# A change to a kernel

A Trainium2 kernel in raw Bass. Each change is traced through the code before it is run; then its result is given, and at the end why.

## The inputs

From the reference program:

~~~python
D_MODEL = 1024
BATCH = 1
SEQ = 1024
DEPTH = 2
DEC_BATCH = 8
DEC_SEQ = 16
PAST_LEN = 1024
CHUNK = 64
Q_BLOCK = 128
N_A = DEPTH // 2
N_B = DEPTH - N_A
A_HEADS = D_MODEL // 128
A_HEAD_DIM = 64
A_V_DIM = 2 * A_HEAD_DIM
A_QK = A_HEADS * 2 * A_HEAD_DIM
A_V = A_HEADS * A_V_DIM
B_HEADS = D_MODEL // 64
B_HEAD_DIM = 64
B_QK = B_HEADS * B_HEAD_DIM
D_FF = 4 * D_MODEL
ROPE_THETA = 10000.0
EPS = 1e-6
NEG = -1e30
kernel_name = 'yoco_diffattn_fox_stream_step'
_drawn_inputs = setup_inputs
def setup_inputs(seed: int = 0) -> dict:
    key = jax.random.key(seed)
    ks = jax.random.split(key, 32)
    f32 = jnp.float32
    D = D_MODEL
    def nrm(k, shape, scale):
        return jax.random.normal(k, shape, f32) * scale
    x_prompt = nrm(ks[0], (BATCH, SEQ, D), 1.0)
    x_sample = nrm(ks[1], (DEC_BATCH, DEC_SEQ, D), 1.0)
    cache_a_k = nrm(ks[2], (N_A, DEC_BATCH, PAST_LEN, 2 * A_HEADS, A_HEAD_DIM), 1.0)
    cache_a_v = nrm(ks[3], (N_A, DEC_BATCH, PAST_LEN, A_HEADS, A_V_DIM), 1.0)
    cache_b_k = nrm(ks[4], (DEC_BATCH, PAST_LEN, B_HEADS, B_HEAD_DIM), 1.0)
    cache_b_v = nrm(ks[5], (DEC_BATCH, PAST_LEN, B_HEADS, B_HEAD_DIM), 1.0)
    cache_b_logf = jax.nn.log_sigmoid(
        jax.random.uniform(ks[6], (DEC_BATCH, PAST_LEN, B_HEADS), f32, 1.0, 5.0)
        + nrm(ks[7], (DEC_BATCH, PAST_LEN, B_HEADS), 1.0))
    norm_attn = 1.0 + nrm(ks[8], (DEPTH, D), 0.02)
    norm_mlp = 1.0 + nrm(ks[9], (DEPTH, D), 0.02)
    w_qkv_a = nrm(ks[10], (N_A, D, 2 * A_QK + A_V), D ** -0.5)
    lambda_q1 = nrm(ks[11], (N_A, A_HEAD_DIM), 0.1)
    lambda_k1 = nrm(ks[12], (N_A, A_HEAD_DIM), 0.1)
    lambda_q2 = nrm(ks[13], (N_A, A_HEAD_DIM), 0.1)
    lambda_k2 = nrm(ks[14], (N_A, A_HEAD_DIM), 0.1)
    subln_a = 1.0 + nrm(ks[15], (N_A, A_V_DIM), 0.02)
    w_o_a = nrm(ks[16], (N_A, A_V, D), A_V ** -0.5)
    norm_kv = 1.0 + nrm(ks[17], (D,), 0.02)
    w_kvf = nrm(ks[18], (D, 2 * B_QK + B_HEADS), D ** -0.5)
    b_f = jax.random.uniform(ks[19], (B_HEADS,), f32, 1.0, 5.0)
    w_q_b = nrm(ks[20], (N_B, D, B_QK), D ** -0.5)
    w_o_b = nrm(ks[21], (N_B, B_QK, D), B_QK ** -0.5)
    w_up = nrm(ks[22], (DEPTH, D, D_FF), D ** -0.5)
    w_down = nrm(ks[23], (DEPTH, D_FF, D), D_FF ** -0.5)
    norm_final = 1.0 + nrm(ks[24], (D,), 0.02)
    return {'x_prompt': x_prompt, 'x_sample': x_sample,
            'cache_a_k': cache_a_k, 'cache_a_v': cache_a_v,
            'cache_b_k': cache_b_k, 'cache_b_v': cache_b_v, 'cache_b_logf': cache_b_logf,
            'norm_attn': norm_attn, 'norm_mlp': norm_mlp, 'w_qkv_a': w_qkv_a,
            'lambda_q1': lambda_q1, 'lambda_k1': lambda_k1, 'lambda_q2': lambda_q2, 'lambda_k2': lambda_k2,
            'subln_a': subln_a, 'w_o_a': w_o_a, 'norm_kv': norm_kv, 'w_kvf': w_kvf, 'b_f': b_f,
            'w_q_b': w_q_b, 'w_o_b': w_o_b, 'w_up': w_up, 'w_down': w_down, 'norm_final': norm_final}
def setup_inputs(seed=0):
    import zlib
    import numpy as np
    out = dict(_drawn_inputs(seed))
    spreads = {}
    factors = {'subln_a': 3.915,
     'norm_kv': 22.489,
     'norm_final': 23.312,
     'norm_mlp': 4.727,
     'cache_b_k': 8.0,
     'cache_b_v': 8.0,
     'cache_b_logf': 8.0}
    for name, (base, spread) in spreads.items():
        noise = np.random.default_rng([zlib.crc32(name.encode()), seed]).standard_normal(out[name].shape)
        drawn = base * np.exp(spread * noise) if base else spread * noise
        out[name] = __import__('jax').numpy.asarray(drawn.astype(out[name].dtype))
    for name, factor in factors.items():
        out[name] = (out[name] * factor).astype(out[name].dtype)
    return out
~~~

## The kernel

This version passes the check below. Parts that the changes do not touch are left out, as marked.

~~~python
from contextlib import ExitStack
import numpy as np
import concourse.bass as bass
from concourse import mybir
F32 = mybir.dt.float32
F32R = mybir.dt.float32r
ALU = mybir.AluOpType
ACT = mybir.ActivationFunctionType
AX = mybir.AxisListType.X
P = 128
D = 1024
KT = D // P
SEQ = 1024
RT = SEQ // P + 1
# ... lines 15 to 23 left out
QS = 64.0 ** -0.5
HALF = 512
# ... lines 26 to 76 left out
        self.ident = self.const[:, C_IDENT:C_IDENT + P]
# ... lines 78 to 88 left out
def scope(core, ctx, tag):
    nc = core.nc
    def sb(name, shape, dt=F32):
        return ctx.enter_context(nc.sbuf_tensor(f"{tag}_{name}", shape, dt))
    def ps(name, shape):
        return ctx.enter_context(nc.psum_tensor(f"{tag}_{name}", shape, F32))
    def sem(name):
        s = nc.alloc_semaphore(name=f"{tag}_{name}")
        core.sems.append(s)
        return s
    return sb, ps, sem
def start_phase(nc, core, x_prompt, x_sample, table, lams):
    with ExitStack() as ctx:
        sb, ps, sem = scope(core, ctx, "st")
# ... lines 103 to 106 left out
        s_load, s_dot, s_exp, s_v = sem("load"), sem("dot"), sem("exp"), sem("v")
        block = ctx.enter_context(nc.Block())
        @block.sync
        def _(sp):
# ... lines 111 to 117 left out
        def _(act):
# ... lines 119 to 121 left out
        def _(dve):
            dve.wait_ge(s_load, 16 * (5 + RT))
            for i in range(2):
                if i:
                    dve.wait_ge(s_dot, 1)
                dve.tensor_tensor_reduce(prod[:], lv[:, 2 * i, :], lv[:, 2 * i + 1, :], 1.0, 0.0,
                                         ALU.mult, ALU.add, dots[:, i:i + 1]).then_inc(s_dot, 1)
            dve.wait_ge(s_exp, 1)
            dve.tensor_tensor(core.neglam[:], ex[:, 1:2], ex[:, 0:1], ALU.subtract).then_inc(s_v, 1)
# ... lines 131 to 133 left out
            dve.tensor_scalar(core.lamcol[:], core.const[:, C_LAM + 1:C_LAM + 2], core.neglam[:, 0:1], -1.0,
                              ALU.mult, ALU.mult).then_inc(s_v, 1)
# ... lines 136 to 138 left out
class Norm:
    def __init__(self, core, sb, ps, sem, kind, gain, src):
        self.core, self.kind, self.gain_src, self.src = core, kind, gain, src
# ... lines 142 to 149 left out
        self.bank = [ps(f"nt{i}", [P, 4, P]) for i in range(2)]
        self.s_pre, self.s_root = sem("pre"), sem("root")
        self.s_gain, self.s_sq, self.s_rs = sem("gain"), sem("sumsq"), sem("rstd")
        self.s_x = [sem("x0"), sem("x1")]
        self.s_xn, self.s_tp, self.s_hi, self.s_lo = sem("xn"), sem("xT"), sem("xhi"), sem("xlo")
    def sync(self, sp):
# ... lines 156 to 160 left out
        if k != "rms":
            for r in range(RT):
                if r >= 2:
                    sp.wait_ge(self.s_tp, 2 * (r - 1))
                sp.dma_start(self.xn[:, r % 2, :], self.src[r * P:(r + 1) * P, :]).then_inc(self.s_x[r % 2], 16)
    def scalar(self, act):
        core = self.core
# ... lines 168 to 176 left out
        def highs(r):
            for g in range(2):
                act.wait_ge(self.s_tp, 2 * r + g + 1)
                act.activation(self.hi[:, 4 * g:4 * g + 4, r * P:(r + 1) * P], self.bank[g][:],
                               ACT.Copy).then_inc(self.s_hi, 1)
# ... lines 182 to 191 left out
    def vector(self, dve):
        core, k = self.core, self.kind
# ... lines 194 to 199 left out
        def lows(r):
            for g in range(2):
                dve.wait_ge(self.s_hi, 2 * r + g + 1)
                hi = self.hi[:, 4 * g:4 * g + 4, r * P:(r + 1) * P]
                dve.tensor_tensor(self.lo[:, 4 * g:4 * g + 4, r * P:(r + 1) * P], self.bank[g][:],
                                  hi.bitcast(F32), ALU.subtract).then_inc(self.s_lo, 1)
# ... lines 206 to 209 left out
        for r in range(RT):
            if k != "plain":
# ... lines 212 to 226 left out
                if k == "rms":
                    dve.scalar_tensor_tensor(x, core.h[:, r, :], self.rstd[:, r, 0:1],
                                             self.gain[:], ALU.mult, ALU.mult).then_inc(self.s_xn, 1)
                else:
                    own(dve.tensor_tensor(xh, xh, self.rstd[:, r, :].unsqueeze(2).to_broadcast([P, 8, P]), ALU.mult))
                    dve.tensor_tensor(xh, xh, self.gain[:].unsqueeze(1).to_broadcast([P, 8, P]),
                                      ALU.mult).then_inc(self.s_xn, 1)
# ... lines 234 to 254 left out
def dense_phase(nc, core, tag, kind, gain, src, pieces, forget=None):
    with ExitStack() as ctx:
        sb, ps, sem = scope(core, ctx, tag)
        norm = Norm(core, sb, ps, sem, kind, gain, src)
# ... lines 259 to 270 left out
        s_raw, s_whi, s_wlo, s_mm, s_ev = sem("raw"), sem("whi"), sem("wlo"), sem("mm"), sem("ev")
        s_rot = sem("rot")
        s_st = [sem("store0"), sem("store1")]
        if forget:
# ... lines 275 to 280 left out
            s_fl, s_fw, s_fm, s_fv, s_fa, s_fo = sem("fl"), sem("fw"), sem("fm"), sem("fv"), sem("fa"), sem("fo")
# ... lines 282 to 284 left out
        def _(sp):
# ... lines 286 to 289 left out
            for i, (w, c0, _, _) in enumerate(pieces):
                wv = w[:, c0:c0 + HALF].rearrange("(k p) n -> p k n", p=P)
# ... lines 292 to 296 left out
        def _(pool):
            if forget:
# ... lines 299 to 301 left out
                pool.tensor_tensor(flo[:], fraw[:], fhi[:].bitcast(F32), ALU.subtract).then_inc(s_fw, 1)
            for i in range(len(pieces)):
                for q in range(2):
# ... lines 305 to 311 left out
                    pool.tensor_tensor(wlo[:, i % 2, 4 * q:4 * q + 4, :], raw[:], hi.bitcast(F32),
                                       ALU.subtract).then_inc(s_wlo, 1)
        @block.tensor
        def _(pe):
# ... lines 316 to 336 left out
        def _(dve):
            norm.vector(dve)
            nrot = 0
            if forget:
# ... lines 341 to 344 left out
                dve.tensor_scalar(u[:], z[:], -1.0, None, ALU.mult).then_inc(s_fv, 1)
# ... lines 346 to 356 left out
                dve.tensor_tensor(t[:], t[:], e[:], ALU.mult).then_inc(s_fv, 1)
                dve.reciprocal(m[:], u[:]).then_inc(s_fv, 1)
                dve.wait_ge(s_fv, 10)
                dve.tensor_tensor(t[:], t[:], m[:], ALU.mult).then_inc(s_fv, 1)
                dve.tensor_scalar(z[:], z[:], 0.0, None, ALU.min).then_inc(s_fv, 1)
                dve.wait_ge(s_fv, 12)
                dve.tensor_tensor(z[:], z[:], t[:], ALU.subtract).then_inc(s_fv, 1)
            for i, (_, c0, do, dst) in enumerate(pieces):
                for r in range(RT):
# ... lines 366 to 368 left out
                    if do == "add":
                        hc = core.h[:, r, dst:dst + HALF]
# ... lines 371 to 384 left out
                    dve.tensor_tensor(tcv, v, cos, ALU.mult).then_inc(s_rot, 1)
                    dve.tensor_tensor(tsv, v, sin, ALU.mult).then_inc(s_rot, 1)
# ... lines 387 to 389 left out
                    dve.tensor_tensor(ov[:, :, 0, :], tcv[:, :, 0, :], tsv[:, :, 1, :], ALU.subtract).then_inc(s_rot, 1)
# ... lines 391 to 394 left out
        def _(act):
# ... lines 396 to 404 left out
            if stores:
                for i, (_, _, do, dst) in enumerate(pieces):
                    prompt, sample, d0 = dst
                    for r in range(RT):
                        n = i * RT + r
                        act.wait_ge(s_ev, n + 1)
                        act.dma_start(rows_of(prompt, sample, r)[:, d0:d0 + HALF],
# ... lines 412 to 416 left out
def mlp_phase(nc, core, tag, gain, w_up, w_down):
    with ExitStack() as ctx:
        sb, ps, sem = scope(core, ctx, tag)
        norm = Norm(core, sb, ps, sem, "rms", gain, None)
        NF, RG = FC // P, 3
# ... lines 422 to 427 left out
        ups = [ps(f"up{i}", [P, HALF]) for i in range(3)]
        dns = [ps(f"dn{i}", [P, HALF]) for i in range(3)]
        s_ur, s_dr, s_uh, s_ul, s_dh, s_dl = (sem(x) for x in ("ur", "dr", "uh", "ul", "dh", "dl"))
        s_um, s_ue, s_sq, s_hh, s_hl, s_dm, s_de = (sem(x) for x in ("um", "ue", "sq", "hh", "hl", "dm", "de"))
        block = ctx.enter_context(nc.Block())
        NU, ND = NF * RG, RT * 2
        STEPS = DFF // FC
        @block.sync
        def _(sp):
# ... lines 437 to 443 left out
        def _(pool):
            pool.sem_inc(s_ul, 1)
            pool.sem_inc(s_dl, 1)
            with pool.Fori(0, STEPS) as i:
                pool.wait_ge(s_uh, i + 1)
                pool.tensor_tensor(up_lo[:], up_raw[:], up_hi[:].bitcast(F32), ALU.subtract).then_inc(s_ul, 1)
                pool.wait_ge(s_dh, i + 1)
                pool.tensor_tensor(dn_lo[:], dn_raw[:], dn_hi[:].bitcast(F32), ALU.subtract).then_inc(s_dl, 1)
        @block.tensor
        def _(pe):
# ... lines 454 to 459 left out
            with pe.Fori(0, STEPS) as i:
                pe.wait_ge(s_ul, i + 2)
                for g in range(RG):
                    for f in range(NF):
                        n = g * NF + f
                        pe.wait_ge(s_hl, i * NU + n + 1)
# ... lines 466 to 471 left out
                for r in range(RT):
                    if r % 3 == 0:
                        pe.wait_ge(s_hl, i * NU + NF * (r // 3 + 1) + 3)
                    for c in range(2):
                        n = 2 * r + c
                        pe.wait_ge(s_de, i * ND + n + 1)
                        for f in range(NF):
                            x = [v[:, f, r * P:(r + 1) * P] for v in (hid_hi, hid_lo)]
                            w = [v[:, f, c * HALF:(c + 1) * HALF] for v in (dn_hi, dn_lo)]
# ... lines 481 to 483 left out
        def _(act):
            norm.scalar(act)
            act.sem_inc(s_sq, 2)
            def up_high(i):
                act.wait_ge(s_ur, i * 16 + 16)
                act.wait_ge(s_um, i * NU + 1)
                act.activation(up_hi[:], up_raw[:], ACT.Copy).then_inc(s_uh, 1)
            def step(i):
                act.wait_ge(s_dr, i * 16 + 16)
                act.wait_ge(s_dm, i * ND + 1)
                act.activation(dn_hi[:], dn_raw[:], ACT.Copy).then_inc(s_dh, 1)
                for n in range(NU):
                    g, f = n // NF, n % NF
                    act.wait_ge(s_um, i * NU + n + 2)
                    act.wait_ge(s_sq, i * NU + n + 1)
                    act.activation(rl[:, n % 2, :], ups[n % 3][:, 0:GW], ACT.Relu).then_inc(s_ue, 1)
                    act.wait_ge(s_sq, i * NU + n + 3)
                    act.activation(hid_hi[:, f, g * GW:(g + 1) * GW], sq[:, n % 2, :], ACT.Copy).then_inc(s_hh, 1)
# ... lines 502 to 507 left out
        def _(dve):
            norm.vector(dve)
            with dve.Fori(0, STEPS) as i:
                def square(n):
                    dve.wait_ge(s_ue, i * NU + n + 1)
                    dve.tensor_tensor(sq[:, n % 2, :], rl[:, n % 2, :], rl[:, n % 2, :], ALU.mult).then_inc(s_sq, 1)
                def low(n):
                    g, f = n // NF, n % NF
                    dve.wait_ge(s_hh, i * NU + n + 1)
                    hi = hid_hi[:, f, g * GW:(g + 1) * GW].bitcast(F32)
                    dve.tensor_tensor(hid_lo[:, f, g * GW:(g + 1) * GW], sq[:, n % 2, :], hi,
                                      ALU.subtract).then_inc(s_hl, 1)
                for n in range(NU):
                    square(n)
                    low(n)
                for n in range(ND):
                    r, c = n // 2, n % 2
                    hc = core.h[:, r, c * HALF:(c + 1) * HALF]
                    dve.wait_ge(s_dm, i * ND + n + 2)
                    dve.tensor_tensor(hc, hc, dns[n % 3][:], ALU.add).then_inc(s_de, 1)
def prompt_attention(nc, core, tag, fox, q_rows, k_rows, v_rows, logf, cum, o_rows):
    with ExitStack() as ctx:
        sb, ps, sem = scope(core, ctx, tag)
        QT, PAIRS, TURNS = SEQ // P, 8, 4
        NM = 2 if fox else 1
        kd, qd = sb("k_dup", [P, QT, 2, 2, 64]), sb("q_dup", [P, QT, 2, 2, 64])
        vr = sb("v_rows", [P, 2, QT, P])
        khi, klo = sb("kT_hi", [P, 2, 2, SEQ], F32R), sb("kT_lo", [P, 2, 2, SEQ], F32R)
        q2 = sb("qT", [P, 2, 2, SEQ], F32R)
        pr = sb("probs", [P, 2, 2, SEQ])
        wT = sb("wT", [P, 2, NM, SEQ])
        ost = sb("o_rows", [P, 2, QT, P])
        nmx, dsum, rinv, fac = (sb(n, [P, 2 * QT]) for n in ("neg_max", "row_sum", "inv_sum", "factor"))
# ... lines 541 to 547 stand in the diff
        if fox:
            q2b = sb("qT_aux", [P, 2, 2, SEQ], F32R)
            lf, c = sb("logf", [P, QT, 16]), sb("cum", [16, SEQ])
            cp = sb("cum_parts", [16, 4, SEQ], F32R)
            s_lf, s_cv, s_cd, s_qb = sem("lf"), sem("cv"), sem("cd"), sem("qb")
            s_ax = [sem("ax0"), sem("ax1")]
        block = ctx.enter_context(nc.Block())
        tiles = [QT - 1 - s % QT for s in range(2 * QT)]
# ... lines 556 to 585 stand in the diff
            j %= 8
            return j < 4, j % 4 // 2, 4 * (j % 2)
        @block.sync
        def _(sp):
            def load_k(p):
                v = k_rows[0:SEQ, bass.ts(p, P)].rearrange("(t p) e -> p t e", p=P)
                for m in range(2):
                    for dup in range(2):
                        sp.dma_start(kd[:, :, m, dup, :], v[:, :, m * 64:m * 64 + 64]).then_inc(s_kd, 16)
            def load_q(p):
                v = q_rows[0:SEQ, bass.ts(p, P)].rearrange("(t p) e -> p t e", p=P)
                for m in range(2):
                    for dup in range(2):
                        sp.dma_start(qd[:, :, m, dup, :], v[:, :, m * 64:m * 64 + 64]).then_inc(s_qd, 16)
            def load_v(p, par):
                sp.dma_start(vr[:, par], v_rows[0:SEQ, bass.ts(p, P)].rearrange(
                    "(t p) e -> p t e", p=P)).then_inc(s_vd[par], 16)
            def load_c(p, par):
                v = cum[bass.ds(p * 2, 2)]
                sp.dma_start(klo[64:66, par].bitcast(F32), v[:, 0:2, :].rearrange("m r k -> r m k")).then_inc(s_ax[par], 16)
                sp.dma_start(q2b[66:68, par].bitcast(F32), v[:, 2:4, :].rearrange("m r k -> r m k")).then_inc(s_ax[par], 16)
            if fox:
                sp.dma_start(lf[:], logf.rearrange("(r p) h -> p r h", p=P)).then_inc(s_lf, 16)
            load_k(0)
            load_q(0)
            load_v(0, 0)
            load_v(1, 1)
            if fox:
                sp.wait_ge(s_cv, 11)
                sp.dma_start(cum[:], cp[:].bitcast(F32)).then_inc(s_cd, 16)
# ... lines 616 to 632 stand in the diff
                        load_c(p, par)
                    sp.wait_ge(s_pv, it * (2 * QT * NM) + QT * NM * (par + 1))
                    load_v(p, par)
        @block.gpsimd
        def _(pool):
            pool.tensor_copy(ident_r[:], core.ident).then_inc(s_c, 1)
# ... lines 639 to 645 stand in the diff
                pool.sem_inc(s_of, 1)
            with pool.Fori(0, TURNS - 1) as it:
                store(it, 0)
                store(it, 1)
            store(TURNS - 1, 0)
# ... lines 651 to 680 stand in the diff
                n = (t + 1) * P
                pe.wait_ge(s_e, it * 32 + (2 * s + m + 1))
                for k0 in range(0, n, HALF):
                    w = min(HALF, n - k0)
                    last = k0 + w == n
                    out = S[m][:, k0 // HALF, 0:w]
                    pe.matmul(out, q2[:, par, m, t * P:(t + 1) * P], khi[:, par, m, k0:k0 + w],
                              start=True, stop=False)
                    ins = pe.matmul(out, (q2b if fox else q2)[:, par, m, t * P:(t + 1) * P],
                                    klo[:, par, m, k0:k0 + w], start=False, stop=True)
                    if last:
                        ins = pe.matmul(out[:, w - P:w], ident_r[:], mask_r[:], start=False, stop=True,
                                        skip_group_check=True)
                ins.then_inc(s_s, 1)
            def weights(turn, s, m):
                n0, it = turn.w[s, m], turn.it
                if fox:
                    pe.wait_ge(s_e, it * 32 + (2 * s + m + 3))
                else:
                    pe.wait_ge(s_w, it * (2 * QT) + (s + 1))
                for x, (k0, cnt) in enumerate(groups[s]):
                    b = (n0 + x) % 2
                    pe.wait_ge(s_te[b], turn.fills(n0 + x) + 1)
                    for y in range(cnt):
                        ins = pe.transpose(T[b][:, y * P:(y + 1) * P], pr[:, s % 2, m, (k0 + y) * P:(k0 + y + 1) * P],
                                           core.ident)
                    ins.then_inc(s_t, 1)
            def values(turn, s, m):
                t, par, it = tiles[s], s // QT, turn.it
                if m == 0:
                    pe.wait_ge(s_oe, it * (2 * QT) + (s + 1))
# ... lines 712 to 718 stand in the diff
                        v = vr[:, par, k, 64 * m:64 * m + 64] if fox else vr[:, par, k, :]
                        ins = pe.matmul(out, wT[:, s % 2, m, k * P:(k + 1) * P], v, start=k == 0, stop=k == t)
                ins.then_inc(s_pv, 1)
            def run(turn):
                for s in range(2 * QT):
# ... lines 724 to 731 stand in the diff
                            weights(turn, s, m if fox else 0)
# ... lines 733 to 773 stand in the diff
                if mine(n):
                    eng.wait_ge(s_t, turn.units(n) + 1)
                    copy(wT[:, s % 2, m, k0 * P:(k0 + cnt) * P], T[n % 2][:, 0:cnt * P]).then_inc(s_te[n % 2], 1)
        @block.scalar
        def _(act):
            def exp(turn, s, m):
                n, col = (tiles[s % (2 * QT)] + 1) * P, 2 * (s % QT) + m
                act.wait_ge(s_nm, turn.it * 32 + (2 * s + m + 1))
                act.activation(pr[:, s % 2, m, 0:n], S[m][:].rearrange("p a b -> p (a b)")[:, 0:n], ACT.Exp,
                               bias=nmx[:, col:col + 1], accum_out=dsum[:, col:col + 1]).then_inc(s_e, 1)
            def copy(o, x):
                return act.activation(o, x, ACT.Copy)
# ... lines 786 to 799 stand in the diff
                run(Turn(it))
            run(Turn(TURNS - 1, last=True))
        @block.vector
        def _(dve):
            if fox:
                k_one, q_one = (core.const[64:P, C_AUX + x:C_AUX + x + 1].to_broadcast([64, 4 * SEQ]) for x in range(2))
                dve.tensor_copy(klo[64:P].rearrange("p a b c -> p (a b c)"), k_one).then_inc(s_c, 1)
                dve.tensor_copy(q2b[64:P].rearrange("p a b c -> p (a b c)"), q_one).then_inc(s_c, 1)
            def cumulate():
                zero = pr[0:16, 0, 0, :]
                dve.memset(zero, 0.0).then_inc(s_cv, 1)
                dve.wait_ge(s_cv, 2)
                dve.tensor_copy(c[:], S[0][0:16, :, :].rearrange("p a b -> p (a b)")).then_inc(s_cv, 1)
                dve.wait_ge(s_cv, 3)
# ... lines 814 to 817 left out
                dve.tensor_tensor(cp[:, 3, :], c[:], cp[:, 2, :].bitcast(F32), ALU.subtract).then_inc(s_cv, 1)
                dve.wait_ge(s_cv, 6)
                dve.tensor_scalar(cp[:, 0, :], cp[:, 2, :].bitcast(F32), -1.0, None, ALU.mult).then_inc(s_cv, 1)
                dve.tensor_scalar(cp[:, 1, :], cp[:, 3, :].bitcast(F32), -1.0, None, ALU.mult).then_inc(s_cv, 1)
# ... lines 822 to 824 left out
            def maximum(turn, s, m):
                n, col = (tiles[s % (2 * QT)] + 1) * P, 2 * (s % QT) + m
# ... lines 827 to 829 left out
            def combine(turn, s):
                d = s % QT
                dve.wait_ge(s_e, turn.it * 32 + (2 * s + 4))
                dve.reciprocal(rinv[:, 2 * d:2 * d + 2], dsum[:, 2 * d:2 * d + 2]).then_inc(s_f, 1)
                if fox:
                    return
                n = (tiles[s] + 1) * P
                dve.wait_ge(s_f, turn.it * (4 * QT) + (2 * s + 1))
                dve.tensor_scalar(fac[:, d:d + 1], dsum[:, 2 * d:2 * d + 1], rinv[:, 2 * d + 1:2 * d + 2],
                                  core.neglam[:, 0:1], ALU.mult, ALU.mult).then_inc(s_f, 1)
                dve.wait_ge(s_f, turn.it * (4 * QT) + (2 * s + 2))
                dve.scalar_tensor_tensor(pr[:, s % 2, 0, 0:n], pr[:, s % 2, 1, 0:n], fac[:, d:d + 1],
                                         pr[:, s % 2, 0, 0:n], ALU.mult, ALU.add).then_inc(s_w, 1)
            def outputs(turn, s):
                t, d, par, it = tiles[s], s % QT, s // QT, turn.it
                dve.wait_ge(s_pv, it * (2 * QT * NM) + (s + 1) * NM)
                if d == 0:
                    dve.wait_ge(s_of, it * 2 + (par + 1))
# ... lines 848 to 868 stand in the diff
                        outputs(turn, s - 1)
                outputs(turn, 2 * QT - 1)
# ... lines 871 to 877 stand in the diff
                run(Turn(it))
            run(Turn(TURNS - 1, last=True))
def decode_attention(nc, core, tag, fox, q_rows, k_new, v_new, k_cache, v_cache, logf_new, logf_cache, cum, o_rows):
    with ExitStack() as ctx:
        sb, ps, sem = scope(core, ctx, tag)
        KR = VR = 4
        kr, vr = sb("k_tiles", [P, KR, D]), sb("v_tiles", [P, VR, D])
        nr, vn = sb("new_rows", [P, 2, D]), sb("v_new", [P, D])
        nT = sb("new_T", [P, 2, KT, P])
        qbd = sb("q_diag", [P, KT, 32])
        kT = sb("kT", [P, 2, KT, P])
        sc = sb("scores", [P, 2, NKEY])
        pr = sb("probs", [P, 2, NKEY])
# ... lines 891 to 894 left out
        KB = [ps(f"kb{x}", [P, 4, P]) for x in range(2)]
        SB = [ps(f"sb{x}", [P, 2, 2, P]) for x in range(2)]
        PB = [ps(f"pb{x}", [P, 2, 2, P]) for x in range(2)]
        OB = [ps(f"ob{x}", [P, P]) for x in range(2)]
        s_new, s_nt, s_ne, s_qb, s_ktr, s_qk, s_sm, s_mx, s_nm, s_e, s_cf, s_ptr, s_pv, s_oe, s_sel, s_st = (
            sem(x) for x in ("new", "nt", "ne", "qb", "ktr", "qk", "sm", "mx", "nm", "exp", "cf", "ptr", "pv", "oe",
                             "sel", "st"))
        s_kd, s_vd = [sem(f"kd{x}") for x in range(KR)], [sem(f"vd{x}") for x in range(VR)]
        s_ke, s_se, s_pe = ([sem(f"{n}{x}") for x in range(2)] for n in ("ke", "se", "pe"))
        s_oo = sem("oo")
        if fox:
# ... lines 906 to 912 left out
            s_lf, s_ct, s_cv, s_cd = sem("lf"), sem("ct"), sem("cv"), sem("cd")
        block = ctx.enter_context(nc.Block())
        W0 = C_WIN[1] if fox else C_WIN[0]
        SU, PU = (3, 2), (4, 3)
        @block.sync
        def _(sp):
            sp.dma_start(nr[:, 0, :], q_rows).then_inc(s_new, 16)
            sp.dma_start(nr[:, 1, :], k_new).then_inc(s_new, 16)
            if fox:
# ... lines 922 to 948 left out
        def _(pool):
# ... lines 950 to 952 left out
            with pool.Fori(0, NB) as b:
                pool.wait_ge(s_sm, b + 1)
                for m in range(2):
                    rows = slice(64 * m, 64 * m + 64)
                    pool.tensor_copy(qbd[rows, :, 16 * m:16 * m + 16], nT[rows, 0, :, bass.ts(b, NQ)]).then_inc(s_qb, 1)
        @block.tensor
        def _(pe):
            for s, n in ((s_ktr, 2 * KR), (s_qk, 2), (s_pv, VR + 1), (s_sm, 1), (s_e, 1),
                         (s_sel, 1), (s_ptr, 1), (s_cf, 1), (s_ke[0], 1), (s_ke[1], 1), (s_se[0], 1),
                         (s_se[1], 1), (s_pe[0], 1), (s_pe[1], 1), (s_oe, 1), (s_oo, 1)):
                pe.sem_inc(s, n)
            pe.wait_ge(s_new, 32)
            for x in range(2):
                for g in range(2):
                    if x:
                        pe.wait_ge(s_ne, g + 1)
                    for c_ in range(4):
                        ins = pe.transpose(KB[g][:, c_, :], nr[:, x, (4 * g + c_) * P:(4 * g + c_ + 1) * P], core.ident)
                    ins.then_inc(s_nt, 1)
            if fox:
                pe.wait_ge(s_lf, 160)
                for t in range(CT):
                    ins = pe.transpose(SB[t // 4][:].rearrange("p a b c -> p (a b c)")[:, (t % 4) * P:(t % 4 + 1) * P],
                                       lf[:, t, :], core.ident)
# ... lines 977 to 983 left out
            def keys(b, t):
                pe.wait_ge(s_kd[t % KR], b * 32 + 16 * (t // KR + 1))
                for g in range(2):
                    pe.wait_ge(s_ke[g], b * CT + t + 1)
                    for c_ in range(4):
                        ins = pe.transpose(KB[g][:, c_, :], kr[:, t % KR, (4 * g + c_) * P:(4 * g + c_ + 1) * P],
                                           core.ident)
                    ins.then_inc(s_ktr, 1)
            def scores(b, t):
                pair = t // 2
                bank, use = pair % 2, pair // 2
                if t % 2 == 0:
                    pe.wait_ge(s_se[bank], b * SU[bank] + use + 1)
                if t == 0:
                    pe.wait_ge(s_qb, b * 2 + 3)
                if t < CT:
                    for g in range(2):
                        pe.wait_ge(s_ke[g], b * CT + t + 2)
                for g in range(2):
                    out = SB[bank][:, t % 2, g, :]
                    for j in range(4):
                        k = kT[:, t % 2, 4 * g + j, :] if t < CT else nT[:, 1, 4 * g + j, :]
                        ins = pe.matmul(out[32 * j:32 * j + 32, :], qbd[:, 4 * g + j, :], k,
                                        start=True, stop=not fox and t < CT, skip_group_check=True)
                    if t == CT:
                        ins = pe.matmul(out, core.ident, core.const[:, bass.ds(b * -16 + (W0 + 112), P)],
                                        start=False, stop=not fox, skip_group_check=True)
                    if fox:
                        ins = pe.matmul(out, hs[:, g, :], cb[:, bass.ds(b, 1), t * P:(t + 1) * P].rearrange(
                            "h a k -> h (a k)"), start=False, stop=True, skip_group_check=True)
                ins.then_inc(s_qk if t < CT else s_sm, 1)
            def probs(b, pair):
                bank, use = pair % 2, pair // 2
                pe.wait_ge(s_pe[bank], b * PU[bank] + use + 1)
                if pair == 0:
                    pe.wait_ge(s_e, b * 2 + 3)
                for t in range(2 * pair, min(2 * pair + 2, CT + 1)):
                    for g in range(2):
                        ins = pe.transpose(PB[bank][:, t % 2, g, :], pr[:, g, t * P:(t + 1) * P], core.ident)
                ins.then_inc(s_ptr, 1)
            def values(b, t):
                pair = t // 2
                if t == 0:
                    pe.wait_ge(s_oe, b + 1)
# ... lines 1028 to 1032 left out
                for g in range(2):
                    for j in range(4):
                        cols = slice((4 * g + j) * P, (4 * g + j + 1) * P)
                        v = vr[:, t % VR, cols] if t < CT else vn[:, cols]
# ... lines 1037 to 1039 left out
            def select(b):
                pe.wait_ge(s_oe, b + 2)
                for g in range(2):
                    out = PB[g][:].rearrange("p a b c -> p (a b c)")
                    pe.wait_ge(s_pe[g], b * PU[g] + PU[g])
                    for j in range(4):
                        if fox:
# ... lines 1047 to 1056 left out
            def stream(bs, bv):
                if bs is not None:
                    keys(bs, 0)
                if bv is not None:
                    probs(bv, 0)
                for t in range(CT + 1):
                    if bs is not None:
                        if t + 1 < CT:
                            keys(bs, t + 1)
                        scores(bs, t)
# ... lines 1067 to 1076 left out
        def evacuation(eng, copy, half):
            other = 1 - half
            def keys(b, t):
                eng.wait_ge(s_ktr, b * 16 + (2 * t + half + 1 + 2 * KR))
                eng.wait_ge(s_qk, b * CT + t + 1)
                copy(kT[:, t % 2, 4 * half:4 * half + 4, :], KB[half][:]).then_inc(s_ke[half], 1)
            def scores(b, pair):
                if pair % 2 != half:
                    return
                n = 2 if pair < CT // 2 else 1
                if n == 2:
                    eng.wait_ge(s_qk, b * CT + 2 * pair + 2 + 2)
                else:
                    eng.wait_ge(s_sm, b + 2)
                if pair < 2:
                    eng.wait_ge(s_e, b * 2 + 1)
                dst = sc[:, :, 2 * pair * P:(2 * pair + n) * P].rearrange("p g (t k) -> p t g k", t=n)
                for x in range(n):
                    ins = copy(dst[:, x], SB[half][:, x])
                ins.then_inc(s_se[half], 1)
            def probs(b, pair):
# ... lines 1098 to 1100 left out
                eng.wait_ge(s_ptr, b * 5 + pair + 2)
                if pair < 2:
                    eng.wait_ge(s_pv, b * (CT + 1) + VR + 1)
                copy(pT[:, 2 * pair:2 * pair + n], PB[other][:, 0:n]).then_inc(s_pe[other], 1)
            def selected(b):
                eng.wait_ge(s_sel, b * 2 + other + 2)
                eng.wait_ge(s_st, b * 16 + 16)
                copy(oo[:, other * HALF:(other + 1) * HALF],
                     PB[other][:].rearrange("p a b c -> p (a b c)")[0:16, :]).then_inc(s_pe[other], 1)
            def stream(bs, bv, outputs):
                if bs is not None:
                    keys(bs, 0)
                if bv is not None:
                    probs(bv, 0)
                for t in range(CT + 1):
                    if bs is not None:
                        if t + 1 < CT:
                            keys(bs, t + 1)
                        if t % 2 == 1 or t == CT:
                            scores(bs, t // 2)
# ... lines 1121 to 1127 left out
        def _(act):
            def copy(o, x):
                return act.activation(o, x, ACT.Copy)
            def outputs(b):
# ... lines 1132 to 1136 left out
                ins.then_inc(s_oe, 1)
            def exps(b):
                for g in range(2):
# ... lines 1140 to 1142 left out
                    act.activation(pr[:, g, :], sc[:, g, :], ACT.Exp, bias=nmx[:, g:g + 1], scale=QS,
                                   accum_out=ds[:, g:g + 1]).then_inc(s_e, 1)
# ... lines 1145 to 1164 left out
        def _(dve):
            if fox:
                dve.memset(zero[:], 0.0).then_inc(s_cv, 1)
                dve.wait_ge(s_lf, 160)
                dve.tensor_tensor(lbd[:].rearrange("p (b h) -> p b h", h=16),
                                  lfn[:].unsqueeze(1).to_broadcast([P, NB, 16]),
                                  core.const[:, C_STREAM:C_STREAM + NB].unsqueeze(2).to_broadcast([P, NB, 16]),
                                  ALU.mult).then_inc(s_cv, 1)
                dve.wait_ge(s_ct, 1)
                for x in range(2):
                    dve.wait_ge(s_cv, 2 + x)
                    src = SB[x][:].rearrange("p a b c -> p (a b c)")
                    dve.tensor_tensor_scan(ca[:, x * HALF:(x + 1) * HALF], src, zero[:, 0:HALF],
                                           ca[:, HALF - 1:HALF] if x else 0.0, ALU.add, ALU.add).then_inc(s_cv, 1)
# ... lines 1179 to 1184 left out
                dve.tensor_scalar(ca[:, 0:PAST], ca[:, 0:PAST], mx[:, 0:1], -1.0 / QS, ALU.subtract,
                                  ALU.mult).then_inc(s_cv, 1)
                dve.wait_ge(s_cv, 7)
                dve.scalar_tensor_tensor(ca[:, PAST:NKEY].rearrange("p (b q) -> p b q", q=NQ),
                                         cn[:].unsqueeze(1).to_broadcast([P, NB, NQ]), -1.0 / QS,
                                         core.const[:, C_STREAM:C_STREAM + NB].unsqueeze(2).to_broadcast([P, NB, NQ]),
                                         ALU.mult, ALU.mult).then_inc(s_cv, 1)
            def maxima(b):
# ... lines 1193 to 1196 left out
                for g in range(2):
                    dve.wait_ge(s_mx, b * 2 + g + 1)
                    dve.tensor_scalar(nmx[:, g:g + 1], mx[:, g:g + 1], -QS, None, ALU.mult).then_inc(s_nm, 1)
            def coefficients(b):
                dve.wait_ge(s_e, b * 2 + 3)
                dve.wait_ge(s_oe, b + 1)
                dve.reciprocal(coef[:], ds[:]).then_inc(s_cf, 2 if fox else 1)
                if not fox:
                    dve.wait_ge(s_cf, b * 2 + 2)
                    dve.tensor_scalar(coef[:], coef[:], core.lamcol[:, 0:1], None, ALU.mult).then_inc(s_cf, 1)
# ... lines 1207 to 1215 left out
def final_phase(nc, core, gain, y_prompt, y_sample):
    with ExitStack() as ctx:
        sb, ps, sem = scope(core, ctx, "fin")
        g, sq, y = sb("gain", [P, D]), sb("sq", [P, 2, D]), sb("y", [P, 2, D])
        ss, rs = sb("ss", [P, RT]), sb("rs", [P, RT])
        s_g, s_ss, s_v, s_y, s_rt = sem("g"), sem("ss"), sem("v"), sem("y"), sem("rt")
        s_o = [sem("o0"), sem("o1")]
        block = ctx.enter_context(nc.Block())
        @block.sync
        def _(sp):
# ... lines 1226 to 1232 left out
        def _(act):
# ... lines 1234 to 1241 left out
        def _(dve):
            dve.wait_ge(s_g, 16)
            for r in range(RT):
                dve.wait_ge(s_ss, r + 1)
                dve.tensor_scalar(rs[:, r:r + 1], ss[:, r:r + 1], 1.0 / D, EPS, ALU.mult, ALU.add).then_inc(s_v, 1)
# ... lines 1247 to 1251 left out
                dve.scalar_tensor_tensor(y[:, r % 2, :], core.h[:, r, :], rs[:, r:r + 1], g[:], ALU.mult,
                                         ALU.mult).then_inc(s_y, 1)
# ... lines 1254 to 1274 left out
        core = Core(nc, ctx, a["head_sel"])
# ... lines 1276 to 1339 left out
~~~

## The check

Each version is built for the chip and then run in the instruction-level simulator with its race detector on. The run must end, and the outputs must be finite and agree with the reference within bounds. A version can fail by a data race, a semaphore race, a deadlock, NaN or inf, wrong values, a read of memory that it has not written, or a refusal by the build. The simulator fills memory that was never written with NaN and refuses most reads of bytes that still belong to an earlier tile. The race detector takes semaphore waits and drains, with what follows from them, as order. Queue order serves between TensorE's matmuls and transposes, except in the row-tile case below; on another engine it does not order a compute instruction's write after an earlier compute instruction's read, whatever the distance. It also counts as data races, when nothing orders them, two engines on one PSUM bank and 32-partition quadrant, reads included; two matmuls from different row tiles of one tiling mode into one bank and quadrant; and two Pool instructions in which different Q7 cores both read or both write the same 16 partitions, the cores being counted from each operand's start partition. A wait on an engine's compute instruction covers its earlier compute instructions. Most reads of SBUF or PSUM bytes last written under another tensor's name are refused, padding included.

## Change 1, to the kernel above

~~~diff
--- before.py
+++ after.py
@@ -541,7 +541,9 @@
         ident_r, mask_r = sb("ident_r", [P, P], F32R), sb("mask_r", [P, P], F32R)
         S = [ps(f"s{m}", [P, 2, HALF]) for m in range(2)]
         T = [ps(f"t{b}", [P, HALF]) for b in range(2)]
-        O = [ps(f"o{b}", [P, P]) for b in range(2)]
+        K = ps("kq", [P, HALF])
+        O = ps("o", [P, P])
+        s_kt, s_ke = sem("kt"), sem("ke")
         s_kd, s_qd, s_t, s_kh, s_s, s_nm, s_e, s_f, s_w, s_pv, s_oe, s_of, s_c = (
             sem(x) for x in ("kd", "qd", "t", "kh", "s", "nm", "exp", "fac", "w", "pv", "oe", "of", "c"))
         s_vd, s_te, s_od = ([sem(f"{n}{b}") for b in range(2)] for n in ("vd", "te", "od"))
@@ -556,30 +558,22 @@
         groups = [[(k, min(4, t + 1 - k)) for k in range(0, t + 1, 4)] for t in tiles]
         kq_steps = [[8 * (s // QT) + j for j in ((6, 7) if s % QT == 6 else (s % QT,) if s % QT < 6 else ())]
                     for s in range(2 * QT)]
-        def turn_units(last):
-            w, kq, n = {}, {}, 0
-            for s in range(2 * QT):
-                for m in range(2):
-                    if m:
-                        for j in kq_steps[s] if not (last and s >= QT) else []:
-                            kq[j] = n
-                            n += 1
-                    if m or fox:
-                        w[s, m if fox else 0] = n
-                        n += len(groups[s])
-            return w, kq, n
-        W_U, KQ_U, NU = turn_units(False)
-        W_L, KQ_L, _ = turn_units(True)
+        w_units, NU = {}, 0
+        for s in range(2 * QT):
+            for m in range(NM):
+                w_units[s, m] = NU
+                NU += len(groups[s])
         class Turn:
             def __init__(self, it, last=False):
                 self.it, self.last = it, last
-                self.w, self.kq = (W_L, KQ_L) if last else (W_U, KQ_U)
+                self.w = w_units
             def units(self, n):
-                return self.it * NU + (8 + n)
+                return self.it * NU + n
             def fills(self, n):
-                return self.it * (NU // 2) + (4 + n // 2)
-            def kq_of(self, s):
-                return [(j, self.kq[j]) for j in kq_steps[s] if j in self.kq]
+                return self.it * (NU // 2) + n // 2
+            def kq_of(self, s, m):
+                units = [] if self.last and s >= QT else kq_steps[s]
+                return units[-1:] if m else units[:-1]
             def has_next(self, s):
                 return not (self.last and s == 2 * QT - 1)
         def kq_parts(j):
@@ -616,17 +610,16 @@
                 sp.wait_ge(s_cd, 16)
                 load_c(0, 0)
                 load_c(1, 1)
-            sp.wait_ge(s_t, 4)
+            sp.wait_ge(s_kt, 4)
             load_k(1)
-            sp.wait_ge(s_t, 8)
+            sp.wait_ge(s_kt, 8)
             load_q(1)
             with sp.Fori(0, TURNS - 1) as it:
-                turn = Turn(it)
                 for par in range(2):
                     p = it * 2 + (2 + par)
-                    sp.wait_ge(s_t, turn.units(KQ_U[8 * par + 3] + 1))
+                    sp.wait_ge(s_kt, it * 16 + (8 * par + 12))
                     load_k(p)
-                    sp.wait_ge(s_t, turn.units(KQ_U[8 * par + 7] + 1))
+                    sp.wait_ge(s_kt, it * 16 + (8 * par + 16))
                     load_q(p)
                     if fox:
                         sp.wait_ge(s_s, it * 32 + 16 * (par + 1))
@@ -639,7 +632,7 @@
             m0 = C_TRI if fox else C_BLK
             pool.tensor_copy(mask_r[:], core.const[:, m0:m0 + P]).then_inc(s_c, 1)
             def store(it, par):
-                pool.wait_ge(s_oe, it * (2 * QT) + (QT * (par + 1) + 2))
+                pool.wait_ge(s_oe, it * (2 * QT) + (QT * (par + 1) + 1))
                 pool.dma_start(o_rows[0:SEQ, bass.ts(it * 2 + par, P)].rearrange("(t p) e -> p t e", p=P),
                                ost[:, par]).then_inc(s_od[par], 16)
                 pool.wait_ge(s_od[par], it * 16 + 16)
@@ -651,30 +644,28 @@
             store(TURNS - 1, 1)
         @block.tensor
         def _(pe):
-            for s, n in ((s_te[0], 1), (s_te[1], 1), (s_e, 2), (s_oe, 2), (s_of, 2)):
+            for s, n in ((s_te[0], 1), (s_te[1], 1), (s_ke, 1), (s_e, 2), (s_oe, 1), (s_of, 2)):
                 pe.sem_inc(s, n)
             if fox:
                 pe.wait_ge(s_lf, 16)
                 for t in range(QT):
                     ins = pe.transpose(S[0][0:16, t // 4, (t % 4) * P:(t % 4 + 1) * P], lf[:, t, :], core.ident)
                 ins.then_inc(s_cv, 1)
-            def kq_unit(j, n, fills, loaded):
+            def kq_unit(j, done, loaded):
                 keys, m, t0 = kq_parts(j)
                 src = kd if keys else qd
                 if j % 4 == 0:
                     pe.wait_ge(s_kd if keys else s_qd, loaded)
-                pe.wait_ge(s_te[n % 2], fills + 1)
+                pe.wait_ge(s_ke, done + 1)
                 for x in range(4):
-                    ins = pe.transpose(T[n % 2][:, x * P:(x + 1) * P],
-                                       src[:, t0 + x, m].rearrange("p a e -> p (a e)"), core.ident)
-                ins.then_inc(s_t, 1)
+                    ins = pe.transpose(K[:, x * P:(x + 1) * P], src[:, t0 + x, m].rearrange("p a e -> p (a e)"),
+                                       core.ident)
+                ins.then_inc(s_kt, 1)
             def scores(turn, s, m):
                 t, par = tiles[s % (2 * QT)], s // QT % 2
                 it = turn.it
                 if s % QT == 0 and m == 0:
-                    n = turn.kq[8 * (s // QT) - 1]
-                    for x in (n - 1, n):
-                        pe.wait_ge(s_te[x % 2], turn.fills(x) + 2)
+                    pe.wait_ge(s_ke, it * 16 + (s // QT * 8 + 9))
                     if fox:
                         pe.wait_ge(s_qb, it * 8 + 4 * (s // QT + 1))
                         pe.wait_ge(s_ax[par], it * 32 + (64 if s == 2 * QT else 32))
@@ -712,7 +703,7 @@
                 if s % QT == 0 and m == 0:
                     pe.wait_ge(s_vd[par], it * 16 + 16)
                 n0 = turn.w[s, m]
-                out = O[s % 2][:, 64 * m:64 * m + 64] if fox else O[s % 2][:]
+                out = O[:, 64 * m:64 * m + 64] if fox else O[:]
                 for x, (k0, cnt) in enumerate(groups[s]):
                     pe.wait_ge(s_te[(n0 + x) % 2], turn.fills(n0 + x) + 2)
                     for k in range(k0, k0 + cnt):
@@ -724,8 +715,8 @@
                     for m in range(2):
                         if turn.has_next(s):
                             scores(turn, s + 1, m)
-                        for j, n in turn.kq_of(s) if m else []:
-                            kq_unit(j, n, turn.fills(n), turn.it * 128 + (128 if j < 8 else 192))
+                        for j in turn.kq_of(s, m):
+                            kq_unit(j, turn.it * 16 + (8 + j), turn.it * 128 + (128 if j < 8 else 192))
                         if fox or m:
                             if s:
                                 values(turn, s - 1, m if fox else 0)
@@ -733,41 +724,37 @@
                 for m in range(NM):
                     values(turn, 2 * QT - 1, m)
             for j in range(8):
-                kq_unit(j, j, j // 2, 64)
+                kq_unit(j, j, 64)
             pe.wait_ge(s_c, 2)
-            for b in range(2):
-                pe.wait_ge(s_te[b], 5)
             if fox:
                 pe.wait_ge(s_cv, 11)
                 pe.wait_ge(s_qb, 4)
                 pe.wait_ge(s_ax[0], 32)
-            first = Turn(0)
-            first.kq = {**first.kq, -1: -1}
-            scores(first, 0, 0)
-            scores(first, 0, 1)
+            scores(Turn(0), 0, 0)
+            scores(Turn(0), 0, 1)
             with pe.Fori(0, TURNS - 1) as it:
                 run(Turn(it))
             run(Turn(TURNS - 1, last=True))
-        def kq_high(eng, j, n, par, units):
+        def kq_high(eng, j, done, par):
             keys, m, t0 = kq_parts(j)
-            eng.wait_ge(s_t, units + 1)
+            eng.wait_ge(s_kt, done + 1)
             if fox and not keys:
-                eng.activation(q2b[0:64, par, m, t0 * P:t0 * P + HALF], T[n % 2][0:64, :], ACT.Copy,
+                eng.activation(q2b[0:64, par, m, t0 * P:t0 * P + HALF], K[0:64, :], ACT.Copy,
                                scale=QS).then_inc(s_qb, 1)
-            eng.activation((khi if keys else q2)[:, par, m, t0 * P:t0 * P + HALF], T[n % 2][:], ACT.Copy,
+            eng.activation((khi if keys else q2)[:, par, m, t0 * P:t0 * P + HALF], K[:], ACT.Copy,
                            scale=1.0 if keys else QS).then_inc(s_kh, 1)
-        def kq_low(eng, j, n, par, highs):
+        def kq_low(eng, j, done, par):
             keys, m, t0 = kq_parts(j)
             cols = slice(t0 * P, t0 * P + HALF)
-            eng.wait_ge(s_kh, highs + 1)
+            eng.wait_ge(s_kh, done + 1)
             if keys:
                 rows = slice(0, 64) if fox else slice(0, P)
-                ins = eng.tensor_tensor(klo[rows, par, m, cols], T[n % 2][rows, :], khi[rows, par, m, cols].bitcast(F32),
+                ins = eng.tensor_tensor(klo[rows, par, m, cols], K[rows, :], khi[rows, par, m, cols].bitcast(F32),
                                         ALU.subtract)
             else:
                 q = q2[64:P, par, m, cols]
-                ins = eng.scalar_tensor_tensor(q, T[n % 2][64:P, :], QS, q.bitcast(F32), ALU.mult, ALU.subtract)
-            ins.then_inc(s_te[n % 2], 1)
+                ins = eng.scalar_tensor_tensor(q, K[64:P, :], QS, q.bitcast(F32), ALU.mult, ALU.subtract)
+            ins.then_inc(s_ke, 1)
         def weights_out(eng, copy, turn, s, m, mine):
             for x, (k0, cnt) in enumerate(groups[s]):
                 n = turn.w[s, m] + x
@@ -786,14 +773,14 @@
             def run(turn):
                 for s in range(2 * QT):
                     for m in range(2):
-                        for j, n in turn.kq_of(s) if m else []:
-                            kq_high(act, j, n, (j // 8 + 1) % 2, turn.units(n))
+                        for j in turn.kq_of(s, m):
+                            kq_high(act, j, turn.it * 16 + (8 + j), (j // 8 + 1) % 2)
                         if turn.has_next(s):
                             exp(turn, s + 1, m)
                         if fox or m:
                             weights_out(act, copy, turn, s, m if fox else 0, lambda n: not fox or n % 2 == 0)
             for j in range(8):
-                kq_high(act, j, j, 0, j)
+                kq_high(act, j, j, 0)
             exp(Turn(0), 0, 0)
             exp(Turn(0), 0, 1)
             with act.Fori(0, TURNS - 1) as it:
@@ -848,21 +835,21 @@
                 if fox:
                     dve.wait_ge(s_f, it * (2 * QT) + (s + 1))
                     dve.tensor_tensor(ost[:, par, t, :].rearrange("p (s e) -> p s e", s=2),
-                                      O[s % 2][:].rearrange("p (s e) -> p s e", s=2),
+                                      O[:].rearrange("p (s e) -> p s e", s=2),
                                       rinv[:, 2 * d:2 * d + 2].unsqueeze(2).to_broadcast([P, 2, 64]),
                                       ALU.mult).then_inc(s_oe, 1)
                 else:
-                    dve.tensor_scalar(ost[:, par, t, :], O[s % 2][:], rinv[:, 2 * d:2 * d + 1], None,
+                    dve.tensor_scalar(ost[:, par, t, :], O[:], rinv[:, 2 * d:2 * d + 1], None,
                                       ALU.mult).then_inc(s_oe, 1)
             def run(turn):
                 for s in range(2 * QT):
                     for m in range(2):
                         if turn.has_next(s):
                             maximum(turn, s + 1, m)
+                        for j in turn.kq_of(s, m):
+                            kq_low(dve, j, turn.it * 16 + (8 + j), (j // 8 + 1) % 2)
                         if fox:
                             weights_out(dve, dve.tensor_copy, turn, s, m, lambda n: n % 2 == 1)
-                        for j, n in turn.kq_of(s) if not m else []:
-                            kq_low(dve, j, n, (j // 8 + 1) % 2, turn.it * 16 + (8 + j))
                         if not m:
                             combine(turn, s)
                     if s:
@@ -871,7 +858,7 @@
             if fox:
                 cumulate()
             for j in range(8):
-                kq_low(dve, j, j, 0, j)
+                kq_low(dve, j, j, 0)
             maximum(Turn(0), 0, 0)
             maximum(Turn(0), 0, 1)
             with dve.Fori(0, TURNS - 1) as it:
~~~

### Trace

1. The diff in order:
   - PSUM: `O` pair becomes `K` ([P, 512]) and one `O` ([P, P]); new semaphores `s_kt`, `s_ke`.
   - `turn_units` goes; `w_units` and `NU` count only weight units; `units`, `fills` and `kq_of(s, m)` change.
   - SP: `load_k`/`load_q` wait on `s_kt`.
   - Pool: the `s_oe` threshold of `store` drops by 1.
   - PE: seeds (`s_ke` 1, `s_oe` 1); `kq_unit` writes `K`; `scores` waits on `s_ke`; `values` writes the one `O`; the prologue loses its `s_te` waits.
   - ACT: `kq_high` reads `K`, called per (s, m).
   - DVE: `kq_low` reads `K`, increments `s_ke`, and moves before `weights_out`; `outputs` reads the one `O`.

2. PSUM space. `S` takes 2 × 4 KiB, `T` 2 × 2 KiB, `K` 2 KiB, and `O`, with its 512 B, the last bank: 8 banks of 8. `K` begins at 12 KiB if packed in order, so it fills one bank and `O` falls in the next. Each transpose and matmul output stays inside one bank. ACT and DVE may read PSUM and Pool gets neither name. Fits.

3. Unit placement. `kq_steps[s]` is `(s % QT,)` plus 8*(s//QT) for s%8 < 6, and (6,7) for s%8 = 6. `units[-1:] if m else units[:-1]` gives nothing at m=0 and j at m=1 for single units; at s=6, unit 6 at m=0 and 7 at m=1; at s=7 both slices are empty. All three engines call the same function, so j runs 0..7, 8..15 in one order. In the last turn s >= 8 yields an empty list.

4. `s_kt`, unseeded, one per unit. ACT waits `done + 1` with done = it*16+8+j; the prologue leaves 8. Turn 0, j=0: waits 9, the ninth unit. Turn 1, j=8: done 32, waits 33, and 8+16+8 units precede. Last turn j=7: done 63, waits 64. SP: par 0 waits 12 (prologue plus units 0..3) before overwriting `kd`, 16 before `qd`; par 1 waits 20 and 24. Each equals the count of reads completed. Does `loaded` still match? j=0 needs 128 (loads 0 and 1), j=8 needs 192, last turn j=0 needs 512 = 8 loads × 64. It matches.

5. `s_ke`, seeded 1, incremented once per `kq_low`. `pe.wait_ge(s_ke, done + 1)` means done lows have finished, so `K` is overwritten only after the previous DVE read. Did ACT also finish reading? `kq_low` waits `s_kh` at done+1, and the increment stands on ACT's second read, which covers the earlier `q2b` read. ACT and DVE therefore never share the bank at one time. `scores` at s=8 waits it*16+17, that is seed + 8 + 8 lows; at s=16 it waits 25, all 24; at s=0 in the prologue 9. The removed `s_te` waits of 5 each are replaced by that 9.

6. Can the weight units' own numbers disagree? Groups per eight tiles: four of 2 and four of 1, 12. `NU` is 24 without fox and 48 with, both even, so parity n%2 carries over turns. Unit n needs n//2 earlier evacuations of its bank; `weights` waits `fills + 1` with seed 1, `values` waits `fills + 2`. Turn 1, n=0, no fox: 12 fills of T[0] per turn, wait 13. Exact. `weights_out` waits `s_t` at it*NU+n+1; `s_t` now counts only `weights` groups. With fox, ACT owns T[0] and DVE T[1], consistent with `lambda n: n % 2`.

7. Single `O`. `values(s', 0)` waits `s_oe >= it*16 + s'+1`; with seed 1 that is it*16+s' outputs, so `outputs(s'-1)` is done before the bank is written. Is the m=1 half safe with fox? It follows m=0 on PE and DVE waits `s_pv` for both halves. Its `start` clears bits over the bank (the Trainium skill, PSUM page), not data, and the m=0 group is already closed. Pool waits it*16 + 8*(par+1) + 1 = seed + outputs of that half. The first store waits 9, the second 17. All consistent.

8. Deadlock: the smaller buffering narrows slack. PE per (s, m): `scores(s+1)`, `kq_unit`, `values(s-1)`, `weights(s)`. ACT: `kq_high`, `exp(s+1)`, `weights_out`. DVE: `maximum(s+1)`, `kq_low`, `weights_out`, `combine` at m=0, `outputs(s-1)` after m=1. Take s=6, m=0: PE unit 6 needs low 5, which DVE issued at s=5, m=1. ACT needs PE's unit 6; DVE's low needs ACT's high. `exp(7,0)` needs `maximum(7,0)`, ahead of the low. `values(5,0)` needs `outputs(4)`, the last DVE item of step 5, which needs `values(4)` of PE's step 5. `weights` needs T evacuations of an earlier substep, since a substep has at most two groups, one per bank. Without fox, `weights(s)` at m=1 needs `combine(s)` at m=0. Every dependence points to an earlier substep or down the PE→ACT/DVE direction in one substep, with no crossing. Turn end: `values(15)` needs `outputs(14)` of step 15; next turn's `values(0)` needs `outputs(15)`, issued after the DVE loop. No cycle is found. SP's par 0 `load_v` waits on `values(7)`, in PE step 8; unit 8 needs only the earlier `load_k`.

9. Removed blocks: do hidden orders vanish? `khi`/`klo`/`q2` of the other parity were last read by `scores`; ACT's high waits `s_kt` from a PE instruction issued later, which covers them, and DVE follows through `s_kh`. Example: j=8 at s=8 writes parity 0, last read by `scores(7)` issued at step 6. `pr[s%2]` overwritten by `exp(s+1)` follows `scores(s+1)`, issued after `weights(s-1)`. `wT[s%2]` evacuation follows `weights(s)`, issued after `values(s-1)` and so after `values(s-2)`. `rinv` rewritten by `combine(s+7)` on the same engine that reads it: its `s_e` wait leads back through `scores(s+7)` to PE work behind `values(s+4)`, which waited `outputs(s+3)`. The order is tighter than with two banks. `pe.wait_ge(s_c, 2)` keeps its place behind prologue units; with fox two engines add to `s_c`, and at that wait PE knows of the DVE increments in both versions, so the edit leaves its facts unaltered.

10. First writes and names: four transposes fill all 512 columns of `K` before ACT reads; `O` gets all 128 columns under its name, two halves with fox. Sem names `kt`, `ke` do not repeat in this tag as printed. `turn = Turn(it)` leaves SP, and the printed loop body uses only `it`. The lines of `maximum` are left out, so whether they name a removed attribute cannot be seen; its column formula is printed and uses none.

11. Weighing: no fault was met. The riskiest access is the rewrite of the single `K` bank while ACT and DVE read it; `pe.wait_ge(s_ke, done + 1)` with seed 1 closes it, and `s_kh` orders the two readers. The single `O` closes on `s_oe`. The forecast is a pass.

Verdict before the run: it passes the check (chance of passing: 90 in 100).

### Result

The version passed the check.

## Why change 1 passed

A near version failed with a data race:

~~~text
PsumBankConflict: PSUM bank conflict (core 0): PE WRITE(pa_o) and the earlier DVE READ(pa_o) both use PSUM bank 7, partitions 0-31, and nothing orders them: the earlier instruction is DVE instruction #238 and engine PE is only synchronized with DVE instructions through #237.
[cut]
~~~

From that version to this one:

~~~diff
--- before.py
+++ after.py
@@ -543,5 +543,5 @@
         T = [ps(f"t{b}", [P, HALF]) for b in range(2)]
         K = ps("kq", [P, HALF])
-        O = ps("o", [P, 2, P])
+        O = ps("o", [P, P])
         s_kt, s_ke = sem("kt"), sem("ke")
         s_kd, s_qd, s_t, s_kh, s_s, s_nm, s_e, s_f, s_w, s_pv, s_oe, s_of, s_c = (
@@ -633,5 +633,5 @@
             pool.tensor_copy(mask_r[:], core.const[:, m0:m0 + P]).then_inc(s_c, 1)
             def store(it, par):
-                pool.wait_ge(s_oe, it * (2 * QT) + (QT * (par + 1) + 2))
+                pool.wait_ge(s_oe, it * (2 * QT) + (QT * (par + 1) + 1))
                 pool.dma_start(o_rows[0:SEQ, bass.ts(it * 2 + par, P)].rearrange("(t p) e -> p t e", p=P),
                                ost[:, par]).then_inc(s_od[par], 16)
@@ -645,5 +645,5 @@
         @block.tensor
         def _(pe):
-            for s, n in ((s_te[0], 1), (s_te[1], 1), (s_ke, 1), (s_e, 2), (s_oe, 2), (s_of, 2)):
+            for s, n in ((s_te[0], 1), (s_te[1], 1), (s_ke, 1), (s_e, 2), (s_oe, 1), (s_of, 2)):
                 pe.sem_inc(s, n)
             if fox:
@@ -704,5 +704,5 @@
                     pe.wait_ge(s_vd[par], it * 16 + 16)
                 n0 = turn.w[s, m]
-                out = O[:, s % 2, 64 * m:64 * m + 64] if fox else O[:, s % 2, :]
+                out = O[:, 64 * m:64 * m + 64] if fox else O[:]
                 for x, (k0, cnt) in enumerate(groups[s]):
                     pe.wait_ge(s_te[(n0 + x) % 2], turn.fills(n0 + x) + 2)
@@ -836,9 +836,9 @@
                     dve.wait_ge(s_f, it * (2 * QT) + (s + 1))
                     dve.tensor_tensor(ost[:, par, t, :].rearrange("p (s e) -> p s e", s=2),
-                                      O[:, s % 2, :].rearrange("p (s e) -> p s e", s=2),
+                                      O[:].rearrange("p (s e) -> p s e", s=2),
                                       rinv[:, 2 * d:2 * d + 2].unsqueeze(2).to_broadcast([P, 2, 64]),
                                       ALU.mult).then_inc(s_oe, 1)
                 else:
-                    dve.tensor_scalar(ost[:, par, t, :], O[:, s % 2, :], rinv[:, 2 * d:2 * d + 1], None,
+                    dve.tensor_scalar(ost[:, par, t, :], O[:], rinv[:, 2 * d:2 * d + 1], None,
                                       ALU.mult).then_inc(s_oe, 1)
             def run(turn):
~~~

The easiest place to break is the output accumulator, now one tensor in one PSUM bank: PE writes it in `values` and DVE reads it in `outputs`. The check's rule counts two engines on one bank and 32-partition quadrant as a conflict, reads included, so disjoint columns give no protection. The skill page on PSUM describes the same hazard.

What keeps it right is the pair `pe.wait_ge(s_oe, it * (2 * QT) + (s + 1))` and the seed `(s_oe, 1)`. With seed 1 the wait needs it*16+s finished outputs, so `outputs(s - 1)` is complete before `values(s)` starts.

The near version kept two halves, `O = ps("o", [P, 2, P])`, 1 KiB inside one bank, and seed `(s_oe, 2)`. There the same wait needs only it*16+s-1 outputs, so `values(s)` could write one half while DVE still read the other in `outputs(s - 1)`. The message fits exactly: PE writes `pa_o` in bank 7, the earlier DVE instruction #238 reads it, and PE is synchronized with DVE only through #237.

The new bank, `K`, is held by `pe.wait_ge(s_ke, done + 1)`, also with seed 1. `kq_low` follows ACT's last read through `s_kh`, so one increment covers both readers.

On a chip. No chip run of this version is shown, and a pass in the simulator leaves that open.

The trace in hindsight. The forecast was right. Step 7 decided it: seed 1 puts `outputs(s-1)` before `values(s)`. Step 5 closes `K` in the same way.

Step 9 has two false indices. "`pr[s%2]` overwritten by `exp(s+1)`": that call writes `pr[:, (s + 1) % 2]`, the slot `weights(s-1)` read. "`rinv` rewritten by `combine(s+7)`": the column is `d = s % QT` with QT = 8, so `combine(s+8)` rewrites it. The chain then runs through `scores(s+8)` to PE work behind `values(s+5)`, which waited for `outputs(s+4)`; the order still holds. Step 8's summary of the dependences is too narrow: inside one substep `kq_low` also waits for ACT's `kq_high`, and `exp(s+1)` for DVE's `maximum(s+1)`. Those two edges run in opposite directions between ACT and DVE, but each starts at the first item of its engine's substep, so they close no cycle.

Step 9's `pr` and `rinv` orders and step 10's remark on `maximum` rest partly on left-out lines. The pass settles in the simulator the deadlock search of step 8 and the removed attributes in step 10.

To carry over. When a double-buffered PSUM accumulator is merged into one bank, check that the seed of its release semaphore drops from two to one, so that the writer waits for the latest read; splitting the bank into column halves does not separate two engines.
